# A change to a kernel

A Trainium2 kernel in raw Bass. Each change is traced through the code before it is run; then its result is given, and at the end why.

## The inputs

From the reference program:

~~~python
D_MODEL = 1024
BATCH = 1
SEQ = 256
DEPTH = 1
CHUNK = 64
D_MIX = 2 * D_MODEL
SSD_WIDTH = D_MIX // 2
SSD_HEAD_DIM = 64
SSD_HEADS = SSD_WIDTH // SSD_HEAD_DIM
SSD_GROUPS = 2
SSD_HPG = SSD_HEADS // SSD_GROUPS
SSD_STATE = 128
SSD_CONV = 4
SSD_CONV_CH = SSD_WIDTH + 2 * SSD_GROUPS * SSD_STATE
SC_WIDTH = D_MIX - SSD_WIDTH
SC_GROUP_DIM = 64
SC_GROUPS = SC_WIDTH // SC_GROUP_DIM
SC_CONV = 3
IN_COLS = SSD_WIDTH + SSD_CONV_CH + SSD_HEADS + 3 * SC_WIDTH
N_EXPERT_GROUPS = 4
EXPERTS_PER_GROUP = 8
N_EXPERTS = N_EXPERT_GROUPS * EXPERTS_PER_GROUP
TOP_K_IN_GROUP = 2
D_FF_EXPERT = D_MODEL // 2
EXPERT_BLOCK = 128
EPS = 1e-6
DEPTH_2 = 4
N_MIXERS = 3
N_FOX_LAYERS = (DEPTH_2 + 2) // 3
N_GLA_LAYERS = (DEPTH_2 + 1) // 3
N_GDN_LAYERS = DEPTH_2 // 3
RMS_EPS = 1e-6
FOX_HEADS = 8
FOX_HEAD_DIM = D_MODEL // FOX_HEADS
FOX_WIDTH = FOX_HEADS * FOX_HEAD_DIM
FOX_BLOCK = 128
FOX_FGATE_BIAS = 3.0
FOX_IN_DIM = 4 * FOX_WIDTH + FOX_HEADS
GLA_HEADS = 4
GLA_RANK = 16
def setup_inputs(seed=0):
    out = dict(first_inputs(seed))
    for name, value in second_inputs(seed + 1).items():
        if name != "x":
            out[name + "_2"] = value
    return out
def setup_inputs(seed=0):
    import zlib
    import numpy as np
    out = dict(_drawn_inputs(seed))
    spreads = {}
    factors = {'fox_q_gain_2': 8.0, 'fox_k_gain_2': 8.0, 'gla_o_gain_2': 4.555, 'gdn_o_gain_2': 5.685}
    for name, (base, spread) in spreads.items():
        noise = np.random.default_rng([zlib.crc32(name.encode()), seed]).standard_normal(out[name].shape)
        drawn = base * np.exp(spread * noise) if base else spread * noise
        out[name] = jnp.asarray(drawn.astype(out[name].dtype))
    for name, factor in factors.items():
        out[name] = (out[name] * factor).astype(out[name].dtype)
    return out
~~~

## The kernel

This version passes the check below. Parts that the changes do not touch are left out, as marked.

~~~python
from contextlib import ExitStack
import concourse.bass as bass
from concourse import mybir
F32 = mybir.dt.float32
F32R = mybir.dt.float32r
I32 = mybir.dt.int32
ALU = mybir.AluOpType
ACT = mybir.ActivationFunctionType
AX = mybir.AxisListType
P = 128
T = 256
NT = T // P
D = 1024
KD = D // P
BLK = 512
EPS = 1e-6
RSQRT_SEED = 1597463007.0
SLOTS = 4
SLOT = KD * BLK
UNITS = 4
UNIT = SLOT // UNITS
PARTS = 3
# ... lines 23 to 27 left out
NG, EPG = 4, 8
NE = NG * EPG
QUAD = 4
CAP = P // QUAD
NQ = NE // QUAD
# ... lines 33 to 38 stand in the diff
VEC_B = [("norm_w", 32), ("gdn_conv_w", 64)]
NA = sum(n for _, n in VEC_A)
NB = sum(n for _, n in VEC_B)
VCOL = {}
for _tab, _start in ((VEC_A, 0), (VEC_B, P)):
    for _name, _n in _tab:
        VCOL[_name] = _start
        _start += _n
# ... lines 47 to 53 left out
PROJ_BASE, _n = {}, 0
for _l in LAYERS:
    PROJ_BASE[_l] = _n
    _n += 2 * PROJ_BLOCKS[_l]
OUT_GROUPS = {_l: 2 if _l == "ssd" else 1 for _l in LAYERS}
UNIT_BASE, PAIR_BASE, _n, _m = {}, {}, 0, 0
for _l in LAYERS:
    UNIT_BASE[_l] = _n
    UNIT_BASE[_l + "_out"] = _n + UNITS * PROJ_BLOCKS[_l]
    _n += UNITS * (PROJ_BLOCKS[_l] + 2 * OUT_GROUPS[_l])
    PAIR_BASE[_l] = _m
    _m += 4 * OUT_GROUPS[_l]
RING_BASE, _n = {}, 0
for _l in LAYERS:
    RING_BASE[_l] = _n
    _n += PROJ_BLOCKS[_l]
    RING_BASE[_l + "_out"] = _n
# ... lines 71 to 77 stand in the diff
    ROWN[_name] = (len(ROWN), _n, _tiles)
    _n += _tiles
SOFT_USE = {"ssd": 1, "fox0": 2, "gdn": 3, "fox1": 4}
ROW_USE = {"ssd": 1, "fox0": 2, "gdn": 3, "fox1": 4}
SHARE = {"ssd": 4, "gla": 2}
SPREAD_BASE, SPREAD_END, _n = {}, [], 0
for _name in ROWN:
    SPREAD_BASE[_name] = _n
    _, _before, _tiles = ROWN[_name]
    for _i in range(_tiles // 2 // SHARE.get(_name, 1)):
        SPREAD_END.append(_before // 2 + (_i + 1) * SHARE.get(_name, 1))
        _n += 1
# ... lines 90 to 92 left out
X_BEFORE = {"moe": 4, "fox0": 6, "gla": 10, "gdn": 14, "fox1": 18, "end": 22}
NORMS = ["ssd", "moe", "fox0", "gla", "gdn", "fox1"]
SPLIT_NORMS = [_n for _n in NORMS if _n != "moe"]
SQS = ["ssd", "moe", "final", "fox0", "gla", "gdn", "fox1"]
HALVED = ("moe", "gla", "gdn", "fox1")
SQ_BEFORE, _n = {}, 0
for _name in SQS:
    SQ_BEFORE[_name] = _n
    _n += 4 if _name in HALVED else 2
def build(nc, x_in, norm_mix, w_in, ssd_conv_w, ssd_conv_b, dt_bias, a_log, d_skip, ssd_norm, sc_conv_w,
# ... lines 103 to 105 left out
    ctx = ExitStack()
    with ctx:
        def sb(name, shape, dt=F32):
            return ctx.enter_context(nc.sbuf_tensor(name, shape, dt))
        def sem(name):
            return ctx.enter_context(nc.semaphore(name))
        ring = sb("ring", [P, SLOTS, SLOT])
        x_res = sb("x_res", [P, NT, D])
# ... lines 114 to 120 stand in the diff
        onehot = sb("onehot", [P, 32])
        colsel64 = sb("colsel64", [P, 8, 16])
        ident = sb("ident", [P, P])
        ones = sb("ones", [P, P])
        qgain = sb("qgain", [P, 1])
        upper = sb("upper", [P, P])
        supper = sb("supper", [P, P])
        slower = sb("slower", [P, P])
        upper64 = sb("upper64", [P, P])
        negmask = sb("negmask", [P, 2, P])
        iota_i = sb("iota_i", [P, CAP], I32)
        iota = sb("iota", [P, CAP])
        vec = sb("vec", [P, 2 * P])
        ss = sb("ss", [P, 12])
        w_dt = sb("w_dt", [P, KD, SSD_H])
        w_f = sb("w_f", [P, 2, KD, FOX_H])
        w_low = sb("w_low", [P, KD, 16])
        w_ab = sb("w_ab", [P, KD, 16])
        w_rt = sb("w_rt", [P, KD, NG + NE])
        w_gup = sb("w_gup", [16, BLK])
        g_ffn = sb("g_ffn", [P, KD // 2, 2])
        cols = sb("cols", [16, 8])
        ncols = sb("ncols", [16, 2])
        dsk = sb("dsk", [P, 8])
        heads = sb("heads", [P, 3, 2 * 16])
        rows = sb("rows", [16, 4, T])
        tok = sb("tok", [P, 8, 16])
        count_i = sb("count_i", [1, 1], I32)
        bank = [ctx.enter_context(nc.psum_tensor(f"bank{i}", [P, 512], F32)) for i in range(8)]
        cmf = cm[:].rearrange("p a b -> p (a b)")
        hnTf = hnT[:].rearrange("p a b -> p (a b)")
        def tiles(a, n, inner=T):
            return cmf[:, a * T:(a + n) * T].rearrange("p (n i) -> p n i", i=inner)
        def b2(i):
            return bank[i][:].rearrange("p (a b) -> p a b", b=T)
# ... lines 156 to 162 stand in the diff
            "ss_ready", "xn_ready", "turned", "hnT_act", "hnT_dve", "x_ready", "gained",
            "hnT_high", "hnT_own", "hnT_split", "high_ready", "low_ready", "unit_done", "proj_copied", "small_done",
            "sq_ready", "sq_summed", "rownorm_ready", "spread_done", "spread_used",
            "out_high", "out_low",
            "lin_ready", "tanh_ready", "z_tanh", "z_ready",
# ... lines 168 to 170 left out
            "rt_done", "rt_arg", "rt_exp", "rt_mask", "rt_rank", "rt_passes", "moe_sel", "moe_sg", "moe_gath", "moe_xg", "moe_tanh",
            "moe_h", "moe_gt", "moe_gtc", "moe_ht", "moe_htc", "moe_ya", "moe_yd", "moe_scat", "moe_acc", "moe_done",
            "fox_s", "fox_l", "fox_e", "fox_p", "fox_t", "fox_tc", "fox_o", "fox_oc",
            "gla_low", "gla_gate", "gla_arg", "gla_ln", "gla_dec", "gla_exp", "gla_qk", "gla_at", "gla_atc", "gla_kt",
            "gla_ktc", "gla_st", "gla_stc", "gla_o", "gla_oc",
            "gdn_row_free", "gdn_beta_exp", "gdn_last", "gdn_col_arg", "gdn_col_exp", "gdn_conv_done", "gdn_qk_ready",
            "gdn_xt", "gdn_xtc", "gdn_kt", "gdn_ktc", "gdn_bc", "gdn_arg", "gdn_exp", "gdn_x", "gdn_turned", "gdn_q_ready",
            "gdn_qt_ready", "gdn_power", "gdn_r", "gdn_r_ready", "gdn_uw", "gdn_u_ready", "gdn_w_ready", "gdn_s",
            "gdn_s_ready", "gdn_ws", "gdn_new", "gdn_o", "gdn_oc",
        )}
        ready = [sem(f"slot_ready{i}") for i in range(SLOTS)]
        ov_ready, ov_used = sem("ov_ready"), sem("ov_used")
        earlier = sb("earlier", [P, 8, 8])
        def column(r, R):
            return onehot[:, 15 - r:15 - r + R]
        def row_of(r, R, n=P):
            return ident[0:R, r:r + 1].to_broadcast([R, n])
        def tf(a, n):
            return cmf[:, a * T:(a + n) * T]
        used_floats = [0]
        def view(*shape):
            size = 1
            for k in shape:
# ... lines 194 to 196 left out
            if len(shape) == 2:
                return a.rearrange("p (a b) -> p a b", a=shape[0])
            return a
        m_xg, m_S, m_SG, m_gt = view(KD, P), view(NT, P), view(NT, P), view(T)
        m_tanh, m_silu, m_h, m_ht, m_y = view(FF), view(FF), view(FF), view(FF), view(2, BLK)
# ... lines 202 to 204 left out
        r_mask, r_gate, r_pm, r_pass = view(NT, NE), view(NT, NE + QUAD), view(NT, NE + QUAD), view(2, 16)
        r_prod = view(NT * NG * EPG).rearrange("p (t g e) -> p t g e", t=NT, g=NG)
        assert used_floats[0] <= 40 * T
# ... lines 208 to 216 left out
        sqf = sq[:].rearrange("p a b c -> p (a b c)")
        g_Q, g_QT, g_R, g_dt = ([a[:, i * 512:(i + 1) * 512] for a in (hnTf, sqf)] for i in range(4))
# ... lines 219 to 225 left out
        g_kbg, g_kdec = tf(32, 4), tf(36, 4)
        def slot_value(n):
            return 32 * (n // SLOTS + 1)
        def released(n):
            for l in LAYERS:
# ... lines 231 to 237 stand in the diff
                if 0 <= i < PROJ_BLOCKS[l] + 2 * OUT_GROUPS[l]:
                    n = RING_BASE[l] + i
                    w = ring[:, n % SLOTS, :].rearrange("p (c n) -> p c n", n=BLK)
                    if i < PROJ_BLOCKS[l] and KINDS[l][i] == "channels":
                        return n, w[:, :, m * P:(m + 1) * P], P
                    return n, w[:, 2 * m:2 * m + 2, :], BLK
        def part(x, u, width):
            return x[:, u % PARTS, :].rearrange("p (c n) -> p c n", n=width)
        def bank_units(layer, b):
            if KINDS[layer][b // 2] == "channels":
                return UNIT_BASE[layer] + 2 * b + 2
            return UNIT_BASE[layer] + UNITS * (b // 2 + 1)
        def block_halves(w, col):
            v = w[:, col:col + BLK].rearrange("(c p) n -> p c n", p=P)
            return [v[:, 0:4, :], v[:, 4:8, :]]
        up_v = [w.rearrange("(q j) (b p r) f -> q b p j (r f)", j=QUAD, p=P, r=2) for w in (w_gate, w_up)]
# ... lines 254 to 265 stand in the diff
                   [SSD_W + SSD_XBC + SSD_H + BLK * i for i in range(2)] +
                   [BLK * i for i in range(2)],
            "fox0": [BLK * i for i in range(8)], "fox1": [BLK * i for i in range(8)],
            "gla": [BLK * i for i in range(6)],
            "gdn": [BLK * i for i in range(6)],
# ... lines 271 to 273 left out
        block = ctx.enter_context(nc.Block())
        @block.sync
        def _(sp):
# ... lines 277 to 285 left out
            assert len(late) == N_LATE
            def load_small(loads, done):
                for dst, src in loads:
                    sp.dma_start(dst, src, allow_slow_non_contiguous=True).then_inc(done, 16)
            for t in range(NT):
                sp.dma_start(x_res[:, t, :], x_in[0, t * P:(t + 1) * P, :]).then_inc(s["x_loaded"], 16)
            def put(n, halves):
                i = n % SLOTS
                if n >= SLOTS:
                    sp.wait_ge(*released(n - SLOTS))
                for dst, src in halves:
                    sp.dma_start(dst, src).then_inc(ready[i], 16)
            def put_block(n, w, col):
                halves = block_halves(w, col)
                put(n, [(slot_half(n % SLOTS, h).rearrange("p (c n) -> p c n", c=4), halves[h]) for h in (0, 1)])
            for l in LAYERS:
                for i, col in enumerate(col_of[l]):
                    if l == "ssd" and i == SLOTS + 2:
                        load_small(late, s["late_loaded"])
                    put_block(RING_BASE[l] + i, w_of[l], col)
                groups = wo_of[l].shape[0] // D
                for i in range(2 * groups):
# ... lines 308 to 322 stand in the diff
                    with sp.If(passes > 1):
                        sp.wait_ge(s["ring_used"], NQ * MOE_STEPS)
# ... lines 325 to 331 stand in the diff
            for k in range(4):
                n, t = k // 2, k % 2
                sp.wait_ge(s["x_ready"], X_BEFORE["end"] - 3 + k)
                c = slice(n * BLK, (n + 1) * BLK)
                sp.dma_start(out[0, t * P:(t + 1) * P, c], x_res[:, t, c]).then_inc(s["out_stored"], 16)
            sp.wait_ge(s["out_stored"], 16 * 4)
        @block.gpsimd
        def _(pool):
# ... lines 340 to 345 left out
            link(nc.gpsimd.affine_select(out=ident[:], in_=ident[:], compare_op=ALU.not_equal, fill=1.0, base=0,
# ... lines 347 to 352 left out
            link(nc.gpsimd.iota(iota_i[:], pattern=[[1, CAP]], base=0, channel_multiplier=0))
            link(nc.gpsimd.tensor_copy(iota[:], iota_i[:]))
            def select(a, op, fill, base, pattern, cmul):
                link(nc.gpsimd.affine_select(out=a, in_=a, compare_op=op, fill=fill, base=base,
# ... lines 357 to 369 left out
        def _(act):
# ... lines 371 to 381 left out
            for tab, dst in zip((VEC_A, VEC_B), staged):
                at = 0
                for name, k in tab:
                    src = srcs[name]
                    flat = src.rearrange("a b c -> (a b c)") if len(src.shape) == 3 else src.rearrange("a b -> (a b)")
                    act.dma_start(dst[at:at + k, :], flat.rearrange("(r p) -> r p", p=P)).then_inc(s["vec_loaded"], 16)
# ... lines 388 to 391 left out
            def half_sum(name, n):
                for t in range(NT):
                    act.wait_ge(s["x_ready"], X_BEFORE[name] - 3 + 2 * n + t)
                    c = slice(n * BLK, (n + 1) * BLK)
# ... lines 396 to 398 left out
            def high(end):
                for u in range(n_high[0], end):
                    n, w, width = unit_of(u)
                    act.wait_ge(ready[n % SLOTS], slot_value(n))
                    if u >= PARTS:
                        act.wait_ge(s["unit_done"], u - PARTS + 1)
                    af(part(w_h, u, width), w, ACT.Copy).then_inc(s["high_ready"], 1)
                n_high[0] = max(n_high[0], end)
            def layer_start(name):
                if name == "ssd":
                    act.wait_ge(s["x_loaded"], 16 * NT)
                    square_sum(name)
                elif name == "fox0":
                    for t in range(NT):
                        act.wait_ge(s["gained"], t + 1)
                        af(sqf[:, t * D:(t + 1) * D], vtm[:, t, :], ACT.Square, accum_out=ss[:, 8 + t:9 + t]).then_inc(s["ss_ready"], 1)
                else:
                    half_sum(name, 0)
                    if name != "moe":
                        high(UNIT_BASE[name] + 2)
                    half_sum(name, 1)
                if name not in ("ssd", "moe"):
                    high(UNIT_BASE[name] + 3)
            def out_high(name, pair, src, n=1):
                k = 2 * (pair % 4)
                if pair >= 4:
                    act.wait_ge(s["unit_done"], UNIT_BASE[name + "_out"] + UNITS + pair % 4 + 1)
                af(hnT_h[:, k:k + 2 * n, :], src, ACT.Copy).then_inc(s["out_high"], n)
            def norm_copies(u, col, split=True):
                for b in (0, 2):
                    act.wait_ge(s["turned"], 4 * u + b + 1)
                    for j in (0, 1):
                        i = af(hnT[:, 2 * b + j, :], b2(4 if b and not split else 6)[:, j, :], ACT.Copy,
                               scale=vec[:, col + 2 * b + j:col + 2 * b + j + 1])
                    i.then_inc(s["hnT_act"], 1)
                    if split:
                        act.wait_ge(s["hnT_act"], 2 * u + b // 2 + 1)
                        af(hnT_h[:, 2 * b:2 * b + 2, :], hnT[:, 2 * b:2 * b + 2, :], ACT.Copy).then_inc(s["hnT_high"], 1)
            def copy_bank(layer, b, dst, scale=1.0):
                g = PROJ_BASE[layer] + b
                done = bank_units(layer, b)
                high(min(done + PARTS, UNIT_BASE[layer + "_out"] + PARTS))
                act.wait_ge(s["unit_done"], done)
# ... lines 442 to 444 left out
            def squares(name, k, src):
                _, before, _ = ROWN[name]
                g = before // 4 + k
                if g >= 2:
                    act.wait_ge(s["sq_summed"], g - 1)
                af(sq[:, g % 2].rearrange("p a b -> p (a b)"), src, ACT.Square).then_inc(s["sq_ready"], 1)
            def silu_z(li, z0, summed):
                act.wait_ge(s["sq_summed"], summed)
                for b in (0, 1):
                    af(sq[:, b].rearrange("p a b -> p (a b)"), cmf[:, (z0 + 4 * b) * T:(z0 + 4 * b + 4) * T],
                       ACT.Tanh).then_inc(s["z_tanh"], 1)
            def softplus_row(k, src, dst, parts):
                act.wait_ge(s["row_arg"], k)
                link(af(dst[0:parts], src[0:parts], ACT.Exp, scale=-1.0))
                af(dst[0:parts], dst[0:parts], ACT.Ln, bias=1.0).then_inc(s["row_ln"], 1)
# ... lines 460 to 469 left out
            assert len(early) == N_EARLY
            for dst, src in early:
                act.dma_start(dst, src, allow_slow_non_contiguous=True).then_inc(s["small_loaded"], 16)
            act.wait_ge(s["vec_ready"], 1)
            norm_copies(0, VCOL["norm_mix"])
            high(PARTS)
            act.wait_ge(s["small_loaded"], 16 * N_EARLY)
            af(ncols[0:16, 0:1], cols[0:16, 0:1], ACT.Exp)
            af(ncols[0:8, 1:2], cols[0:8, 4:5], ACT.Exp).then_inc(s["cols_ready"], 1)
            def ssd_tanh(b):
                if b in SSD_TANH_AFTER:
                    act.wait_ge(s["lin_ready"], SSD_TANH_AFTER.index(b) + 1)
                    af(vtm[:, 1, :], vtm[:, 0, :], ACT.Tanh).then_inc(s["tanh_ready"], 1)
# ... lines 483 to 501 left out
            for i in range(8):
                c, hq = i // 4, i % 4
                act.wait_ge(s["ssd_seg"], i + 1)
                m = hnTf[:, (i % 2) * 512:(i % 2) * 512 + 512]
                if c == 1:
                    ce = hnTf[:, 1024 + (i % 2) * 512:1536 + (i % 2) * 512]
# ... lines 508 to 523 left out
            act.dma_start(cmf[:, 40 * T:44 * T], final_norm.rearrange("(a d) -> a d", a=1).to_broadcast([P, D]))\
               .then_inc(s["fnorm_loaded"], 16)
# ... lines 526 to 531 left out
            def act_quad(it, used, base):
                act.wait_ge(used, base + STEPS_UP - 1)
# ... lines 534 to 538 left out
                act.wait_ge(used, base + MOE_STEPS)
# ... lines 540 to 588 left out
            def gla():
# ... lines 590 to 597 left out
                for b in range(4):
                    copy_bank("gla", 4 + b, vtm[:, b % 2, (b // 2) * BLK:(b // 2 + 1) * BLK])
                    if b:
                        act.wait_ge(s["gla_dec"], 1)
                        dst, src, scale = ((20, 16, 1.0), (24, 16, -1.0), (28, 28, 1.0))[b - 1]
                        af(tf(dst, 4), tf(src, 4), ACT.Exp, scale=scale / 16).then_inc(s["gla_exp"], 1)
# ... lines 604 to 619 left out
            def gdn():
# ... lines 621 to 625 left out
                for b in range(12):
                    copy_bank("gdn", b, tf(2 * b, 2), 0.5 if b >= 8 else 1.0)
                    if b in GDN_TANH_AFTER:
                        k = GDN_TANH_AFTER.index(b)
                        act.wait_ge(s["lin_ready"], 3 + k + 1)
                        af(vtm[:, 1, :], vtm[:, 0, :], ACT.Tanh).then_inc(s["tanh_ready"], 1)
# ... lines 632 to 670 left out
        def _(dve):
# ... lines 672 to 735 left out
            def norm(name, col):
                u = NORMS.index(name)
                token_scale(name)
                for t in range(NT):
                    src = vtm if name == "fox0" else x_res
                    v.tensor_scalar(hn[:, t, :], src[:, t, :], ss[:, 4 + t:5 + t], None,
                                    ALU.mult).then_inc(s["xn_ready"], 1)
                for b in (1, 3):
# ... lines 744 to 750 left out
                    v.tensor_copy(hnT_h[:, 2 * b:2 * b + 2, :], hnT[:, 2 * b:2 * b + 2, :]).then_inc(s["hnT_own"], 1)
# ... lines 752 to 756 left out
            def row_roots(name, R, scale):
                r, before, n = ROWN[name]
                dve.wait_ge(s["sq_summed"], (before + n) // 4)
# ... lines 760 to 779 left out
            def add_projection(li):
                done = UNIT_BASE[LAYERS[li] + "_out"] + 2 * UNITS * (OUT_GROUPS[LAYERS[li]] - 1)
                following = ["moe", "gla", "gdn", "fox1", None][li]
                for k in range(4):
# ... lines 784 to 788 left out
                    dve.wait_ge(s["unit_done"], done + UNITS * (n + 1))
# ... lines 790 to 815 left out
            def conv_silu(k, t0, weights, stride, bias, done, units, turned):
                lin = [vtm[:, 0, i * T:(i + 1) * T] for i in range(4)]
                conv([cm[:, t0 + i, :] for i in range(4)], lin, weights, stride, 4, bias, units).then_inc(s["lin_ready"], 1)
# ... lines 819 to 930 left out
            def ssd_out(i, spread):
# ... lines 932 to 936 left out
            dve.wait_ge(s["rt_done"], 1)
# ... lines 938 to 995 left out
            def dve_quad(q, it, g, used, base):
# ... lines 997 to 1008 left out
                dve.wait_ge(used, base + STEPS_UP)
# ... lines 1010 to 1012 left out
            def dve_quad_end(it, used, base):
                dve.wait_ge(used, base + MOE_STEPS)
# ... lines 1015 to 1042 left out
            dve.wait_ge(s["fnorm_loaded"], 16)
            for t in range(NT):
                v.tensor_tensor(vtm[:, t, :], x_res[:, t, :], tf(40, 4), ALU.mult).then_inc(s["gained"], 1)
            token_scale("final")
            dve.wait_ge(s["gained"], NT)
            for t in range(NT):
                v.tensor_scalar(x_res[:, t, :], vtm[:, t, :], ss[:, 4 + t:5 + t], None, ALU.mult).then_inc(s["x_ready"], 1)
            dve.wait_ge(s["x_ready"], X_BEFORE["fox0"])
            def fox(occ, li, name):
# ... lines 1052 to 1075 left out
                def logits(h):
                    dve.wait_ge(s["fox_s"], occ * FOX_H + h + 1)
                    src = bank[f_banks[h % 3]]
# ... lines 1079 to 1296 left out
        def _(pe):
# ... lines 1298 to 1329 left out
            def project(name, first, end):
                for i in range(first, end):
                    kind = KINDS[name][i]
                    for m in range(UNITS):
                        u, g = UNIT_BASE[name] + UNITS * i + m, PROJ_BASE[name] + 2 * i
# ... lines 1335 to 1339 left out
                        if kind == "channels":
                            wh, wl = part(w_h, u, P), part(w_l, u, P)
                            for k in range(KD):
                                x = products(b2((g + m // 2) % 4)[:, m % 2, :], (wh[:, k, :], wl[:, k, :]),
                                             (hnT_h[:, k, :], hnT_l[:, k, :]), k == 0, k == KD - 1)
                        else:
                            wh, wl = part(w_h, u, BLK), part(w_l, u, BLK)
                            for t in range(NT):
                                for j in (0, 1):
                                    k, tt = 2 * m + j, slice(t * P, (t + 1) * P)
                                    x = products(bank[(g + t) % 4][:], (hnT_h[:, k, tt], hnT_l[:, k, tt]),
                                                 (wh[:, j, :], wl[:, j, :]), k == 0, k == KD - 1)
                        x.then_inc(s["unit_done"], 1)
            def sum_squares(name, R, pick, batches=None):
                _, before, n = ROWN[name]
                for i in range(n):
# ... lines 1356 to 1360 left out
                    for t in range(NT):
                        x = mm(bank[SUM_BANK][:, t * R:(t + 1) * R], sq[:, g % 2, i % 4, t * P:(t + 1) * P], pick(i),
                               start=(i == 0 and t == 0), stop=(i == n - 1 and t == NT - 1), skip_group_check=True)
                    if i % 4 == 3:
                        x.then_inc(s["sq_summed"], 1)
# ... lines 1366 to 1381 left out
            def out_projection(name, groups=None):
                for g in (range(OUT_GROUPS[name]) if groups is None else groups):
                    for n in (0, 1):
                        if name == "ssd" and g == 0 and n == 1:
                            pe.wait_ge(s["ssd_yready"], 1)
                        for m in range(UNITS):
                            u = UNIT_BASE[name + "_out"] + UNITS * (2 * g + n) + m
# ... lines 1389 to 1391 left out
                            wh, wl = part(w_h, u, BLK), part(w_l, u, BLK)
                            for t in range(NT):
                                for j in (0, 1):
                                    k, tt = 2 * m + j, slice(t * P, (t + 1) * P)
                                    x = products(bank[t + 2 * n][:], (hnT_h[:, k, tt], hnT_l[:, k, tt]),
                                                 (wh[:, j, :], wl[:, j, :]), g == 0 and k == 0,
                                                 g == OUT_GROUPS[name] - 1 and k == KD - 1)
                            x.then_inc(s["unit_done"], 1)
            pe.wait_ge(s["ident_ready"], 1)
            pe.wait_ge(s["vec_loaded"], 16 * (len(VEC_A) + len(VEC_B)))
            tr(bank[5][:, 0:NA], cm[0:NA, 0, 0:P], ident[0:NA, 0:NA]).then_inc(s["vec_turned"], 1)
            tr(bank[5][:, P:P + NB], cm[0:NB, 1, 0:P], ident[0:NB, 0:NB]).then_inc(s["vec_turned"], 1)
# ... lines 1404 to 1408 left out
            pe.wait_ge(s["small_loaded"], 16 * N_EARLY)
# ... lines 1410 to 1420 left out
            for k in range(4):
# ... lines 1422 to 1424 left out
                for j in range(4):
                    x = tr(b4(k % 2)[:, j, :], cm[:, 8 + 4 * hf + j, c * P:(c + 1) * P], ident[:])
# ... lines 1427 to 1430 left out
            for g in range(2):
                tr(b4(3)[:, g, :], cm[:, 16 + g, 0:P], ident[:])
            mm(bank[3][:, 2 * P:2 * P + 16], row_of(P - 1, P), tok[:, 0, :], start=True, stop=True)
            for j in range(4):
                c, g = j // 2, j % 2
                x = mm(b4(2)[:, j, :], cm[:, 16 + g, c * P:(c + 1) * P], cm[:, 18 + g, c * P:(c + 1) * P], start=True, stop=True)
# ... lines 1437 to 1440 left out
            for g in range(2):
                x = mm(bank[6 + g][:], tiles(30, 1, P)[:, g, :], hn[:, 0, g * BLK:(g + 1) * BLK], start=True, stop=True)
# ... lines 1443 to 1452 left out
            for i in range(8):
# ... lines 1454 to 1459 left out
                for j in range(4):
                    h = 4 * hq + j
                    dst = b2(2 + hq)[64 * (h % 2):64 * (h % 2) + 64, j // 2, c * P:(c + 1) * P]
                    m = hnTf[:, (i % 2) * 512 + j * P:(i % 2) * 512 + (j + 1) * P]
                    x = mm(dst, vtm[:, c, 64 * h:64 * h + 64], m, start=True, stop=(c == 0))
                    if c == 1:
                        ce = hnTf[:, 1024 + (i % 2) * 512 + j * P:1024 + (i % 2) * 512 + (j + 1) * P]
# ... lines 1467 to 1473 left out
            u = NORMS.index("moe")
            for t in range(NT):
                pe.wait_ge(s["x_ready"], X_BEFORE["moe"] - 1 + t)
                for k in range(KD):
# ... lines 1478 to 1481 left out
            normed("moe")
            pe.wait_ge(s["late_loaded"], 16 * N_LATE)
            for t in range(NT):
                for k in range(KD):
                    x = mm(bank[5][:, t * (NG + NE):(t + 1) * (NG + NE)], hnT[:, k, t * P:(t + 1) * P], w_rt[:, k, :],
                           start=(k == 0), stop=(k == KD - 1))
            x.then_inc(s["rt_done"], 1)
# ... lines 1489 to 1495 left out
            def gather(g, acc):
                pe.wait_ge(s["moe_sel"], g + 1)
                pe.wait_ge(s["moe_acc"], acc)
                for k in range(KD):
                    for t in range(NT):
                        own = slice(2 * P * (k // 2) + k % 2, 2 * P * (k // 2 + 1), 2)
                        x = mm(b4(5 + k // 4)[:, k % 4, :], hn[:, t, own], m_S[:, t, :],
                               start=(t == 0), stop=(t == NT - 1))
                x.then_inc(s["moe_gath"], 1)
            def pe_quad(q, it, g, wait_slot, release):
# ... lines 1506 to 1515 stand in the diff
                pe.wait_ge(s["moe_sg"], it + 1)
                pe.wait_ge(s["moe_gtc"], it + 1)
                for t in range(NT):
                    x = tr(bank[7][:, t * P:(t + 1) * P], m_SG[:, t, :], ident[:])
                x.then_inc(s["moe_gt"], 1)
                pe.wait_ge(s["moe_h"], it + 2)
                pe.wait_ge(s["moe_htc"], it + 1)
                for c in range(STEPS_DOWN):
                    x = tr(b4(2)[:, c, :], m_h[:, c * P:(c + 1) * P], ident[:])
                x.then_inc(s["moe_ht"], 1)
# ... lines 1526 to 1536 stand in the diff
                pe.wait_ge(s["moe_ya"], it + 1)
                pe.wait_ge(s["moe_yd"], it + 1)
                pe.wait_ge(s["moe_xg"], g + 2)
                for k in range(4):
# ... lines 1541 to 1553 stand in the diff
                with pe.Fori(1, passes) as p:
# ... lines 1555 to 1561 stand in the diff
                pe.wait_ge(s["row_ready"], use)
                for k, (src, R) in enumerate(pairs):
                    x = tr(bank[5][:, T + R * k:T + R * k + R], src, ident[0:R, 0:R])
                x.then_inc(s["row_turned"], 1)
            def fox(occ, li, name):
# ... lines 1567 to 1580 left out
                def scores(h):
# ... lines 1582 to 1584 left out
                    q, kk = cm[:, h, :], cm[:, 8 + h, :]
# ... lines 1586 to 1591 left out
                for h in range(FOX_H):
# ... lines 1593 to 1605 left out
                    mm(o[:, 0:P], vtm[:, 0, h * P:(h + 1) * P], pt[:, 0:P], start=True, stop=True)
                    mm(o[:, P:T], vtm[:, 0, h * P:(h + 1) * P], pt[:, P:2 * P], start=True, stop=False)
                    mm(o[:, P:T], vtm[:, 1, h * P:(h + 1) * P], pt[:, 2 * P:3 * P], start=False, stop=True)\
                        .then_inc(s["fox_o"], 1)
                out_projection(name)
            def gla():
# ... lines 1612 to 1623 left out
                for h in range(GLA_H):
                    for t in range(NT):
                        i, tt = 2 * h + t, slice(t * P, (t + 1) * P)
                        x = mm(b4(i // 4)[:, i % 4, :], cm[:, 4 + h, tt], cm[:, h, tt], start=True, stop=True)
                x.then_inc(s["gla_at"], 1)
                for t in range(NT):
                    for h in range(GLA_H):
                        x = tr(b4(2 + t)[:, h, :], cm[:, 28 + h, t * P:(t + 1) * P], ident[:])
                x.then_inc(s["gla_kt"], 1)
                kdec = [tf(40 + 2 * t, 2) for t in range(NT)]
                def update(c):
                    t, lo = c // 2, 64 * (c % 2)
                    for h in range(GLA_H):
                        x = mm(b2(2 * (c % 2) + h // 2)[:, h % 2, :], kdec[t][lo:lo + 64, h * P:(h + 1) * P],
                               vtm[lo:lo + 64, t, h * GLA_DV:(h + 1) * GLA_DV], start=True, stop=True)
                    x.then_inc(s["gla_st"], 1)
                pe.wait_ge(s["gla_atc"], 1)
                for h in range(GLA_H):
                    for j in (0, 1):
                        for t in range(NT):
                            i = 2 * h + t
                            mm(b2(4 + h)[:, j, t * P:(t + 1) * P], vtm[:, t, h * GLA_DV + j * P:h * GLA_DV + (j + 1) * P],
# ... lines 1646 to 1649 left out
                for c in range(1, 4):
                    pe.wait_ge(s["gla_stc"], c)
                    for h in range(GLA_H):
                        for j in (0, 1):
                            x = mm(b2(4 + h)[:, j, c * 64:(c + 1) * 64], gla_states[(c - 1) % 2][:, h, j * P:(j + 1) * P],
                                   cm[:, h, c * 64:(c + 1) * 64], start=False, stop=(c == 3 and j == 1), skip_group_check=True)
# ... lines 1656 to 1661 left out
            def gdn():
# ... lines 1663 to 1680 left out
                for k in range(4):
# ... lines 1682 to 1684 left out
                    for j in range(4):
                        x = tr(b4(k % 2)[:, j, :], cm[:, 8 + 4 * hf + j, c * P:(c + 1) * P], ident[:])
                    x.then_inc(s["gdn_xt"], 1)
                pe.wait_ge(s["gdn_qk_ready"], 1)
                for c in range(NT):
                    for h in range(GDN_QH):
                        x = tr(b4(2 + c)[:, h, :], cm[:, 4 + h, c * P:(c + 1) * P], ident[:])
# ... lines 1692 to 1695 left out
                def decays(c, hf):
# ... lines 1697 to 1699 left out
                    for j in range(2):
                        k = cm[:, 4 + 2 * hf + j, cc]
                        mm(b4(b[1])[:, j, :], k, k, start=True, stop=True)
                        x = mm(b4(b[1])[:, 2 + j, :], k, cm[:, 2 * hf + j, cc], start=True, stop=True)
                    x.then_inc(s["gdn_bc"], 1)
                decays(0, 0)
                for c in range(NT):
# ... lines 1707 to 1736 left out
                    for hf in (0, 1):
                        pe.wait_ge(s["gdn_r_ready"], 14 * c + 13 + hf)
                        R = blocks(g_R[hf])
                        for h in range(4):
                            if c == 1:
                                mm(b4(g_banks[hf][4])[:, h, :], blocks(g_kbg)[:, 4 * hf + h, :], R[:, h, :], start=True, stop=True)
                            x = mm(b4(g_banks[hf][3])[:, h, :], R[:, h, :], vtm[:, c, (4 * hf + h) * P:(4 * hf + h + 1) * P],
# ... lines 1744 to 1793 left out
~~~

## The check

Each version is built for the chip and then run in the instruction-level simulator with its race detector on. The run must end, and the outputs must be finite and agree with the reference within bounds. A version can fail by a data race, a semaphore race, a deadlock, NaN or inf, wrong values, a read of memory that it has not written, or a refusal by the build. The simulator fills memory that was never written with NaN and refuses most reads of bytes that still belong to an earlier tile.

## Change 1, to the kernel above

~~~diff
--- before.py
+++ after.py
@@ -33,6 +33,7 @@
 FF = 512
 STEPS_UP, STEPS_DOWN = KD, FF // P
 MOE_STEPS = STEPS_UP + STEPS_DOWN
+EXTRA = 5
 VEC_A = [("ssd_conv_w", 48), ("ssd_conv_b", 12), ("ssd_norm", 8), ("sc_conv_w", 24), ("sc_norm", 8),
          ("norm_mix", 8), ("norm_ffn", 8), ("fox_q_gain", 2), ("fox_k_gain", 2), ("gla_o_gain", 2),
          ("gla_b_gate", 4), ("gdn_o_gain", 1)]
@@ -71,7 +72,7 @@
     _n += 2 * OUT_GROUPS[_l]
     if _l == "ssd":
         RING_BASE["moe"] = _n
-        _n += NQ * MOE_STEPS
+        _n += NQ * MOE_STEPS - EXTRA
 ROWN = {}
 _n = 0
 for _name, _tiles in (("sc", 8), ("ssd", 8), ("fox0", 16), ("gla", 8), ("gdn_qk", 8), ("gdn_o", 8), ("fox1", 16)):
@@ -114,7 +115,8 @@
         hn = sb("hn", [P, NT, D])
         hnT = sb("hnT", [P, KD, T])
         hnT_h, hnT_l = sb("hnT_h", [P, KD, T], F32R), sb("hnT_l", [P, KD, T], F32R)
-        w_h, w_l = sb("w_h", [P, PARTS, UNIT], F32R), sb("w_l", [P, PARTS, UNIT], F32R)
+        w_hl = sb("w_hl", [P, 2 * PARTS, UNIT], F32R)
+        w_h, w_l = w_hl[:, 0:PARTS, :], w_hl[:, PARTS:2 * PARTS, :]
         cm = sb("cm", [P, 44, T])
         vtm = sb("vtm", [P, NT, D])
         sq = sb("sq", [P, 2, 4, T])
@@ -156,7 +158,7 @@
         def b4(i):
             return bank[i][:].rearrange("p (a b) -> p a b", b=P)
         s = {n: sem(n) for n in (
-            "x_loaded", "vec_loaded", "small_loaded", "late_loaded", "fnorm_loaded", "out_stored", "ring_used",
+            "x_loaded", "vec_loaded", "small_loaded", "late_loaded", "fnorm_loaded", "out_stored", "ring_used", "extra_ready",
             "pool_chain", "ident_ready", "consts_ready",
             "dve_chain", "act_chain", "moe_chain", "pass_chain", "sp_turn",
             "vec_turned", "vec_ready", "cols_ready",
@@ -231,7 +233,8 @@
                 b = RING_BASE[l]
                 if b <= n < b + PROJ_BLOCKS[l] + 2 * OUT_GROUPS[l]:
                     return s["low_ready"], UNIT_BASE[l] + UNITS * (n - b + 1)
-            return s["ring_used"], n - RING_BASE["moe"] + 1
+            e = n - RING_BASE["moe"]
+            return s["ring_used"], e + 1 + (EXTRA if e >= SLOTS else 0)
         def unit_of(u):
             for l in LAYERS:
                 i, m = (u - UNIT_BASE[l]) // UNITS, (u - UNIT_BASE[l]) % UNITS
@@ -254,12 +257,25 @@
         down_v = w_down.rearrange("(q j) (c p) n -> q c p j n", j=QUAD, p=P)
         def slot_half(i, h):
             return ring[:, i, h * (SLOT // 2):(h + 1) * (SLOT // 2)]
-        def moe_halves(i, q, j):
+        w_hl_f = w_hl[:].rearrange("p a b -> p (a b)")
+        cm_free = cm[:, 24:40, :].rearrange("p a b -> p (a b)")
+        H = SLOT // 2
+        extra = [[vtm[:].rearrange("p a b -> p (a b)"), sq[:].rearrange("p a b c -> p (a b c)")],
+                 [cm_free[:, 0:H], cm_free[:, H:2 * H]],
+                 [w_hl_f[:, 0:H], w_hl_f[:, H:2 * H]],
+                 [w_hl_f[:, 2 * H:3 * H], hnT_h[:].rearrange("p a b -> p (a b)")],
+                 [hnT_l[:].rearrange("p a b -> p (a b)"), hnT[:].rearrange("p a b -> p (a b)")]]
+        assert len(extra) == EXTRA
+        def ring_halves(i):
+            return [slot_half(i, h) for h in (0, 1)]
+        def moe_loads(halves, q, j):
             if j < STEPS_UP:
-                return [(slot_half(i, h).rearrange("p (e x) -> p e x", e=QUAD // 2),
+                return [(halves[h].rearrange("p (e x) -> p e x", e=QUAD // 2),
                          up_v[j % 2][q, j // 2][:, 2 * h:2 * h + 2, :]) for h in (0, 1)]
-            return [(slot_half(i, h).rearrange("p (e f) -> p e f", e=QUAD // 2),
+            return [(halves[h].rearrange("p (e f) -> p e f", e=QUAD // 2),
                      down_v[q, j - STEPS_UP][:, 2 * h:2 * h + 2, :]) for h in (0, 1)]
+        def expert_of(halves, e):
+            return halves[e // 2][:, (e % 2) * (SLOT // QUAD):(e % 2 + 1) * (SLOT // QUAD)].bitcast(F32)
         col_of = {
             "ssd": [SSD_W + BLK * i for i in range(3)] +
                    [SSD_W + SSD_XBC + SSD_H + D + BLK * i for i in range(4)] +
@@ -308,15 +324,28 @@
                     g = groups - 1 - i // 2
                     put_block(RING_BASE[l + "_out"] + i, wo_of[l][g * D:(g + 1) * D, :], BLK * (i % 2))
                 if l == "ssd":
-                    base = RING_BASE["moe"]
-                    for j in range(MOE_STEPS):
-                        put(base + j, moe_halves((base + j) % SLOTS, 0, j))
-                    with sp.Fori(1, NQ) as q:
+                    n = RING_BASE["moe"]
+                    for q in (0, 1):
                         for j in range(MOE_STEPS):
-                            i = (base + j) % SLOTS
+                            k = j - SLOTS
+                            if q == 0 and 0 <= k < EXTRA:
+                                if k == 0:
+                                    sp.wait_ge(s["sq_summed"], 4)
+                                if k == 2:
+                                    sp.wait_ge(s["unit_done"], UNIT_BASE["ssd_out"] + 4 * UNITS)
+                                if k == EXTRA - 1:
+                                    sp.wait_ge(s["rt_done"], 1)
+                                for dst, src in moe_loads(extra[k], q, j):
+                                    sp.dma_start(dst, src.bitcast(dst.dtype)).then_inc(s["extra_ready"], 16)
+                            else:
+                                put(n, moe_loads(ring_halves(n % SLOTS), q, j))
+                                n += 1
+                    with sp.Fori(2, NQ) as q:
+                        for j in range(MOE_STEPS):
+                            i = (n + j) % SLOTS
                             sp.wait_ge(s["ring_used"], q * MOE_STEPS + (j - SLOTS + 1))
                             sp.sem_inc(s["sp_turn"], 1)
-                            for dst, src in moe_halves(i, q, j):
+                            for dst, src in moe_loads(ring_halves(i), q, j):
                                 sp.dma_start(dst, src).then_inc(ready[i], 16)
                     sp.wait_ge(s["rt_passes"], 1)
                     passes = sp.value_load(count_i[0:1, 0:1], min_val=1, max_val=T // CAP)
@@ -325,7 +354,7 @@
                         with sp.Fori(1, passes) as p:
                             with sp.Fori(0, NQ) as q:
                                 for j in range(MOE_STEPS):
-                                    for dst, src in moe_halves(0, q, j):
+                                    for dst, src in moe_loads(ring_halves(0), q, j):
                                         sp.dma_start(dst, src).then_inc(ov_ready, 16)
                                     sp.wait_ge(ov_used, (p - 1) * (NQ * MOE_STEPS) + q * MOE_STEPS + (j + 1))
                                     sp.sem_inc(s["sp_turn"], 1)
@@ -1506,10 +1535,10 @@
                 pe.wait_ge(s["moe_xg"], g + 1)
                 pe.wait_ge(s["moe_h"], it + 1)
                 for j in range(STEPS_UP):
-                    w, a, b = wait_slot(q, j).rearrange("p (e r f) -> p e r f", e=QUAD, r=2), j % 2, j // 2
+                    w, a, b = wait_slot(q, j), j % 2, j // 2
                     for r in (0, 1):
                         for e in range(QUAD):
-                            x = mm(bank[a][CAP * e:CAP * (e + 1), :], m_xg[:, 2 * b + r, CAP * e:CAP * (e + 1)], w[:, e, r, :],
+                            x = mm(bank[a][CAP * e:CAP * (e + 1), :], m_xg[:, 2 * b + r, CAP * e:CAP * (e + 1)], expert_of(w, e)[:, r * FF:(r + 1) * FF],
                                    start=(b == 0 and r == 0), stop=(b == KD // 2 - 1 and r == 1), tile_position=(0, CAP * e))
                     x.then_inc(release, 1)
                 gather(g + 1, it + 1)
@@ -1526,11 +1555,11 @@
                 pe.wait_ge(s["moe_htc"], it + 2)
                 pe.wait_ge(s["moe_acc"], it + 1)
                 for c in range(STEPS_DOWN):
-                    w = wait_slot(q, STEPS_UP + c).rearrange("p (e n) -> p e n", e=QUAD)
+                    w = wait_slot(q, STEPS_UP + c)
                     for n in (0, 1):
                         for e in range(QUAD):
                             x = mm(bank[3 + n][CAP * e:CAP * (e + 1), :], m_ht[:, c * P + CAP * e:c * P + CAP * (e + 1)],
-                                   w[:, e, n * BLK:(n + 1) * BLK], start=(c == 0), stop=(c == STEPS_DOWN - 1),
+                                   expert_of(w, e)[:, n * BLK:(n + 1) * BLK], start=(c == 0), stop=(c == STEPS_DOWN - 1),
                                    tile_position=(0, CAP * e))
                     x.then_inc(release, 1)
                 pe.wait_ge(s["moe_gtc"], it + 2)
@@ -1541,13 +1570,20 @@
                     t, n = k // 2, k % 2
                     x = mm(bank[[5, 6, 3, 4][k]][:], m_gt[:, t * P:(t + 1) * P], m_y[:, n, :], start=True, stop=True)
                 x.then_inc(s["moe_scat"], 1)
-            base = RING_BASE["moe"]
+            def first_slot(q, j):
+                if SLOTS <= j < SLOTS + EXTRA:
+                    pe.wait_ge(s["extra_ready"], 32 * (j - SLOTS + 1))
+                    return extra[j - SLOTS]
+                n = RING_BASE["moe"] + (j if j < SLOTS else j - EXTRA)
+                pe.wait_ge(ready[n % SLOTS], slot_value(n))
+                return ring_halves(n % SLOTS)
             def ring_slot(q, j):
-                i = (base + j) % SLOTS
-                pe.wait_ge(ready[i], q * (32 * MOE_STEPS // SLOTS) + slot_value(base + j))
-                return ring[:, i, :]
+                n = RING_BASE["moe"] + MOE_STEPS - EXTRA + j
+                pe.wait_ge(ready[n % SLOTS], (q - 1) * (32 * MOE_STEPS // SLOTS) + slot_value(n))
+                return ring_halves(n % SLOTS)
             gather(0, 1)
-            with pe.Fori(0, NQ) as q:
+            pe_quad(0, 0, 0, first_slot, s["ring_used"])
+            with pe.Fori(1, NQ) as q:
                 pe_quad(q, q, q, ring_slot, s["ring_used"])
             passes = pe.value_load(count_i[0:1, 0:1], min_val=1, max_val=T // CAP)
             with pe.If(passes > 1):
@@ -1555,7 +1591,7 @@
                     gather(p * (NQ + 1), p * NQ + 1)
                     def ov_slot(q, j):
                         pe.wait_ge(ov_ready, (p - 1) * (32 * NQ * MOE_STEPS) + q * (32 * MOE_STEPS) + 32 * (j + 1))
-                        return ring[:, 0, :]
+                        return ring_halves(0)
                     with pe.Fori(0, NQ) as q:
                         pe_quad(q, p * NQ + q, p * (NQ + 1) + q, ov_slot, ov_used)
             def turn_rows(use, name, pairs):
~~~

### Trace

1. The hunks in order.
   - `EXTRA = 5` is added.
   - The moe share of `RING_BASE` shrinks from 96 blocks to 91.
   - `w_h` and `w_l` become slices of one F32R tensor `w_hl` [P, 6, 1024].
   - The semaphore `extra_ready` is added.
   - `released` gets a new count for moe blocks.
   - `extra` names five two-half areas: vtm+sq, cm 24:40, w_hl, w_hl+hnT_h, hnT_l+hnT. `moe_loads` and `expert_of` replace the old slot view.
   - SP loads quad 0 steps 4..8 into `extra`, unrolls quads 0 and 1, and loops from 2.
   - The overflow loads use `ring_halves(0)`.
   - The matmul operands in `pe_quad` go through `expert_of`.
   - PE runs quad 0 with `first_slot` and quads 1..7 with `ring_slot`. `ov_slot` returns halves.

2. Sizes. SLOT = 8*512 = 4096 floats, so H = 2048. vtm is 2*1024, sq is 2*4*256, cm 24:40 is 16*256 = 2*2048, w_hl is 6*1024 = 3*2048, and hnT, hnT_h and hnT_l are 2048 each. Every half fits exactly. w_hl takes the same bytes as w_h and w_l did, so SBUF does not grow.

3. Weight layout. The upper load makes `"p (e x) -> p e x"` with e = 2, x = 1024, from `up_v[...][:, 2*h:2*h+2, :]`. `expert_of(w, e)` takes half e//2 at offset (e%2)*1024, and `r*FF:(r+1)*FF` picks 512 inside it. For e = 3, r = 1 this is half 1, floats 1536:2048, matching the old `(e r f)` order. The down step takes `n*BLK:(n+1)*BLK` of the same 1024 floats. Values agree.

4. Are the F32R areas legal? The load uses `src.bitcast(dst.dtype)`, so both sides have one dtype and SP's hardware-generated DMA has no cast to make. PE reads through `.bitcast(F32)`, as wide as before, and the moving operand is still 512 columns. No illegal operand is visible.

5. Does ring accounting survive? PE increments `ring_used` once per step, extra steps included. Moe ring blocks e = 0..3 end at counts 1..4; e = 4 is step 9, count 10. `e + 1 + EXTRA` gives 10. The last, e = 90, gives 96 = 8*12. For q = 1, j = 0 the block is e = 7, which waits for e = 3, count 4: right. In SP's loop, q = 2, j = 0 waits for 24-3 = 21, the count of global step 20, whose slot it reuses. The last trip, q = 7, j = 11, waits for 92, the count of step 91. Those counts hold.

6. Ready values. PE's `ring_slot` for q = 1, j = 0 uses n = base+7, where SP's second unrolled quad starts. Each later quad adds 32*12/4 = 96, three loads of 32 per slot. For q = 7, j = 11 it is 576 plus `slot_value(base+18)`, and 18 further loads of that slot have been counted. The ring's waits remain exact, because reuse of slot i waits for release before the next pair increments `ready[i]`.

7. Can SP and PE deadlock? Before extra 0, SP has put base+3, whose slot comes from the last ssd output block, released by `low_ready`. The extra waits are `sq_summed` 4 (sc 2 + ssd 2), `unit_done` at UNIT_BASE["ssd_out"]+16 (2 groups * 2 * 4), and `rt_done` 1. All are incremented by PE before `pe_quad(0, ...)`, and `rt_done` needs no extra load. No cycle appears.

8. Are the borrowed bytes free? Putting base+3 requires the last output unit's low part, and parts are reused only after `unit_done` of unit u-3, so at least 13 of the 16 output units are done. Units m = 0 to 3 of the second group's first half have then read all eight k rows, so the sources of hnT_h are consumed. The wait for all 16 frees w_hl and hnT_h. `rt_done` follows the router matmuls on hnT, and PE matmuls complete in order. hnT and hnT_l are therefore free of those reads.

9. Two places rest on lines left out. Where `half_sum("moe", ...)` puts its squares is hidden; fox0 puts its own in `sqf`, and if moe did too it would cross extra 0. The base and total of `view` are also hidden: the printed moe views add to 5168 floats against 24*256 = 6144. Neither is taken as a fault.

10. Is the new completion semaphore sound? SP issues for each extra block
   `sp.dma_start(dst, src.bitcast(dst.dtype)).then_inc(s["extra_ready"], 16)`
   twice, so k = 0 brings 32, k = 1 another 32, up to 160. The consumer has
   `pe.wait_ge(s["extra_ready"], 32 * (j - SLOTS + 1))`:
   32 at step 4, 64 at step 5, 96, 128, 160.

11. What keeps k = 1's increments behind k = 0's completion? Between k = 0 and k = 1 there is no SP wait. Before k = 2 the wait is on `unit_done`, before k = 4 on `rt_done`; k = 3 has none. None of these observes an earlier extra load finishing. All ten DMAs may be in flight together. The Trainium skill's page "DMA: Bandwidth & Descriptors" says that completion is not FIFO per issuing engine, that each engine's last descriptor adds its own +1, and that two DMAs in flight on one semaphore let a wait pass before the earlier one has landed; it asks for one semaphore per in-flight slot.

12. Concretely, value 32 can be both halves of k = 0, or half 0 of k = 0 plus half 0 of k = 1, or a mixture of engine increments. In the second case PE's step 4 reads `sq` (experts 2 and 3) before its load has landed. Only the wait for 160 needs every increment. Could PE's lateness close it? PE reaches step 4 after `moe_xg`, `moe_h` and `ready` waits, none of which depends on extra loads, so this is likely timing and not order.

13. Comparison with existing forms: ring blocks use `ready[i]`, one semaphore per slot, with release before the next pair. Overflow shares `ov_ready`, but SP waits for `ov_used` after each pair. Here neither device is present for the waits 32, 64, 96 and 128.

14. Weighing. The arithmetic and layout hold. The shared `extra_ready` with partial thresholds is ambiguous on every schedule and first appears at quad 0, step 4. The hidden scratch target of `half_sum` is a lesser, unproved risk of a data race. The forecast is a semaphore race on `extra_ready`.

Verdict before the run: it fails with a semaphore race (chance of passing: 20 in 100).

### Result

The version was refused by the build.

~~~text
ValueError: only gpsimd can initiate dmas that cast (dtypes that differ, or float32r to float32r), but attempted to cast in_=AP(tensor=DRamTensorHandle(name='in_w_gate', shape=VecI64([32, 1024, 512]), dtype=dt.float32r, base_partition=0, manual_sbuf_range=None, manual_base_name=None, donated_from=None), offset=393216, ap=[[1024, 128], [524288, 2], [1, 1024]], const_val=None, runtime_checks=(), dep_tracking_offset=None) to out=AP(tensor=SBTensorHandle(name='w_hl', shape=VecI64([128, 6, 1024]), dtype=dt.float32r, base_partition=0, manual_sbuf_range=None, manual_base_name=None, donated_from=None), offset=0, ap=[[6144, 128], [1024, 2], [1, 1024]], const_val=None, runtime_checks=(), dep_tracking_offset=None)
  line 1827, in kernel: build(nc, *args, out)
  line 291, in build: @block.sync
  line 339, in _: sp.dma_start(dst, src.bitcast(dst.dtype)).then_inc(s["extra_ready"], 16)
~~~

## Why change 1 failed

Another version passed the same check. Against the failing version (the hunks that bear on the fault; 3 others are left out):

~~~diff
--- before.py
+++ after.py
@@ -114,9 +114,12 @@
         x_res = sb("x_res", [P, NT, D])
         hn = sb("hn", [P, NT, D])
         hnT = sb("hnT", [P, KD, T])
-        hnT_h, hnT_l = sb("hnT_h", [P, KD, T], F32R), sb("hnT_l", [P, KD, T], F32R)
-        w_hl = sb("w_hl", [P, 2 * PARTS, UNIT], F32R)
-        w_h, w_l = w_hl[:, 0:PARTS, :], w_hl[:, PARTS:2 * PARTS, :]
+        with ExitStack() as parts:
+            def split(name, shape):
+                return parts.enter_context(nc.sbuf_tensor(name, shape, F32R))
+            hnT_h, hnT_l = split("hnT_h", [P, KD, T]), split("hnT_l", [P, KD, T])
+            w_h, w_l = split("w_h", [P, PARTS, UNIT]), split("w_l", [P, PARTS, UNIT])
+        spare = sb("spare", [P, 2 * KD * T + 2 * PARTS * UNIT])
         cm = sb("cm", [P, 44, T])
         vtm = sb("vtm", [P, NT, D])
         sq = sb("sq", [P, 2, 4, T])
@@ -257,14 +261,11 @@
         down_v = w_down.rearrange("(q j) (c p) n -> q c p j n", j=QUAD, p=P)
         def slot_half(i, h):
             return ring[:, i, h * (SLOT // 2):(h + 1) * (SLOT // 2)]
-        w_hl_f = w_hl[:].rearrange("p a b -> p (a b)")
         cm_free = cm[:, 24:40, :].rearrange("p a b -> p (a b)")
         H = SLOT // 2
         extra = [[vtm[:].rearrange("p a b -> p (a b)"), sq[:].rearrange("p a b c -> p (a b c)")],
-                 [cm_free[:, 0:H], cm_free[:, H:2 * H]],
-                 [w_hl_f[:, 0:H], w_hl_f[:, H:2 * H]],
-                 [w_hl_f[:, 2 * H:3 * H], hnT_h[:].rearrange("p a b -> p (a b)")],
-                 [hnT_l[:].rearrange("p a b -> p (a b)"), hnT[:].rearrange("p a b -> p (a b)")]]
+                 [cm_free[:, 0:H], cm_free[:, H:2 * H]], [spare[:, 0:H], spare[:, H:2 * H]],
+                 [spare[:, 2 * H:3 * H], spare[:, 3 * H:4 * H]], [spare[:, 4 * H:5 * H], hnTf]]
         assert len(extra) == EXTRA
         def ring_halves(i):
             return [slot_half(i, h) for h in (0, 1)]
@@ -275,7 +276,7 @@
             return [(halves[h].rearrange("p (e f) -> p e f", e=QUAD // 2),
                      down_v[q, j - STEPS_UP][:, 2 * h:2 * h + 2, :]) for h in (0, 1)]
         def expert_of(halves, e):
-            return halves[e // 2][:, (e % 2) * (SLOT // QUAD):(e % 2 + 1) * (SLOT // QUAD)].bitcast(F32)
+            return halves[e // 2][:, (e % 2) * (SLOT // QUAD):(e % 2 + 1) * (SLOT // QUAD)]
         col_of = {
             "ssd": [SSD_W + BLK * i for i in range(3)] +
                    [SSD_W + SSD_XBC + SSD_H + D + BLK * i for i in range(4)] +
@@ -336,7 +337,7 @@
                                 if k == EXTRA - 1:
                                     sp.wait_ge(s["rt_done"], 1)
                                 for dst, src in moe_loads(extra[k], q, j):
-                                    sp.dma_start(dst, src.bitcast(dst.dtype)).then_inc(s["extra_ready"], 16)
+                                    sp.dma_start(dst, src).then_inc(extra_ready[k], 16)
                             else:
                                 put(n, moe_loads(ring_halves(n % SLOTS), q, j))
                                 n += 1
~~~

The build refuses the load of the third extra block. `w_hl = sb("w_hl", [P, 2 * PARTS, UNIT], F32R)` makes two halves of `extra[2]` float32r. SP then issues `sp.dma_start(dst, src.bitcast(dst.dtype))`, which relabels the weight as float32r to match. The message names the rule: a DMA whose dtypes differ, or that goes float32r to float32r, is a cast, and only gpsimd may start one. The Trainium skill's DMA page agrees: a float32r source is read as float32, so a float32r destination always casts, and casting belongs to GpSimd.

The message's numbers fit k = 2. There j = 6, so `up_v[0][0, 3]` is `w_gate` at 3 * 128 * 1024 = 393216, and the destination is `w_hl` at offset 0. Blocks 0 and 1 live in F32 tensors (`vtm`, `sq`, `cm`) and were accepted.

The repair cures it. The split tensors are allocated in `parts` and closed. The F32 tensor `spare` of 4096 + 6144 = 10240 floats, which is 5H, is then allocated, likely over the same bytes. `extra` points at `spare`, and both bitcasts go, so source and destination are F32.

On a chip. The build refuses this version, so no program exists and nothing reaches a chip.

The trace in hindsight. Step 4 went wrong: "both sides have one dtype and SP's hardware-generated DMA has no cast to make". It assumed that equal dtypes mean no cast. The printed code showed `F32R` on `w_hl`, `hnT_h` and `hnT_l`, and a DMA queue that is SP. The skill's DMA page states that a float32r destination always casts. Together they decided the case before the run.

Steps 10 to 13 found another fault: partial thresholds of 32 to 128 on one `extra_ready`, with no wait by SP for an earlier extra load. The reasoning agrees with the skill's warning, but it is not run, since the build stopped first. The passing version counts each block on its own semaphore, `extra_ready[k]`; the lines where PE waits on it are not printed.

Step 14 ranked that fault first, although a build refusal comes before any schedule. The counts in steps 2, 5, 6 and 7 hold on recount.

To carry over. When a change makes a float32r tensor the destination of a DMA issued from SP or ACT, treat it as a cast even if the source is bitcast to float32r. Give the DMA a plain float32 tensor over those bytes, or issue it from GpSimd, which may cast; otherwise expect the build to refuse it.
